# A change to a kernel

A Trainium2 kernel in raw Bass. Each change is traced through the code before it is run; then its result is given, and at the end why.

## The inputs

From the reference program:

~~~python
D_MODEL = 1024
BATCH = 1
SEQ = 512
DEPTH = 1
D_INNER = 2 * D_MODEL
D_ATTN = D_INNER // 2
D_SSM = D_INNER - D_ATTN
SB_HEAD_DIM = 64
SB_HEADS = D_ATTN // SB_HEAD_DIM
SSM_HEAD_DIM = 64
SSM_HEADS = D_SSM // SSM_HEAD_DIM
SSM_GROUPS = 2
SSM_STATE = 128
CONV_WIDTH = 4
SSD_CHUNK = 128
Q_BLOCK = 128
NORM_EPS = 1e-6
D_XBC = D_SSM + 2 * SSM_GROUPS * SSM_STATE
D_PROJ = 4 * D_ATTN + D_XBC + SSM_HEADS + D_SSM
DT_MIN = 1e-3
DT_MAX = 1e-1
DEPTH_2 = 2
N_MIXERS = 2
RWKV_HEAD = 64
RWKV_HEADS = D_MODEL // RWKV_HEAD
DECAY_LORA = 64
AAA_LORA = 64
MV_LORA = 32
GATE_LORA = 160
GN_EPS = 64e-5
N_RWKV_BRANCHES = 6
ATT_HEADS = 16
QK_HEAD = 64
V_HEAD = 64
Q_LORA = 256
KV_LORA = 128
IDX_HEADS = 8
IDX_DIM = 64
TOPK_MAX = 256
DSA_IN = Q_LORA + KV_LORA + IDX_DIM + IDX_HEADS
REL_BUCKETS = 32
REL_MAX_DIST = 128
D_FF = 2816
CONV_W = 3
DN_ALPHA = (2 * DEPTH_2) ** 0.25
DN_BETA = (8 * DEPTH_2) ** -0.25
LN_EPS = 1e-5
_drawn_inputs = setup_inputs
def setup_inputs(seed=0):
    out = dict(first_inputs(seed))
    for name, value in second_inputs(seed + 1).items():
        if name != "x":
            out[name + "_2"] = value
    return out
def setup_inputs(seed=0):
    import zlib
    import numpy as np
    out = dict(_drawn_inputs(seed))
    spreads = {}
    factors = {'conv_b': 6.389,
     'd_skip': 3.56,
     'rwkv_w1_2': 4.648,
     'rwkv_w2_2': 4.692,
     'rwkv_a0_2': 5.624,
     'rwkv_k_k_2': 8.0,
     'rwkv_k_a_2': 4.902,
     'rwkv_lnx_g_2': 8.0,
     'rwkv_lnx_b_2': 8.0,
     'dsa_q_norm_g_2': 8.0,
     'dsa_kv_norm_g_2': 8.0,
     'dsa_kidx_g_2': 8.0,
     'dsa_kidx_b_2': 8.0,
     'ffn_conv_b_2': 6.081}
    for name, (base, spread) in spreads.items():
        noise = np.random.default_rng([zlib.crc32(name.encode()), seed]).standard_normal(out[name].shape)
        drawn = base * np.exp(spread * noise) if base else spread * noise
        out[name] = jnp.asarray(drawn.astype(out[name].dtype))
    for name, factor in factors.items():
        out[name] = (out[name] * factor).astype(out[name].dtype)
    return out
~~~

## The kernel

This version passes the check below. Parts that the changes do not touch are left out, as marked.

~~~python
import numpy as np
import concourse.bass as bass
from concourse import mybir
from contextlib import ExitStack
P = 128
T = 512
D = 1024
KT = D // P
NB = T // P
HD = 64
H = D // HD
D_SSM = 1024
# ... lines 13 to 20 left out
NEG = -1e30
C0 = float(np.exp(-0.5))
BAND = T + P
TAKEN = -3e38
EXP_UP = 1 + 2e-6
SB_W = [T - P * i for i in range(NB)]
SB_AT = [0, 512, 1024, 896]
SB_N = 1280
# ... lines 29 to 42 left out
def square_constants():
# ... lines 44 to 48 left out
    pair = [(p >> (i + 1) == f >> (i + 1)) & (((p >> i) & 1) == 1) & (((f >> i) & 1) == 0) for i in range(6)]
    first_t = (p >> 1 == f >> 1) & ((p & 1) == 0) & ((f & 1) == 1)
    beside = lambda a, b: np.concatenate([np.asarray(a, np.float32), np.asarray(b, np.float32)], axis=1)
    out["lt_le64"] = beside(p < f, p <= f)
    out["first64"] = beside(pair[0], first_t)
    out["ident64"], out["pairs64_0"], out["pairs64_1"], out["pairs64_2"] = (
        beside(p == f, p == f), beside(pair[1], pair[2]), beside(pair[3], pair[4]), beside(pair[5], p == f))
    return np.concatenate([np.asarray(out[m], np.float32) for m in MATS], axis=1)
def late_constant():
    out = np.zeros((P, SB_N), np.float32)
    p, f = np.arange(P)[:, None], np.arange(P)[None, :]
    for i in range(NB):
# ... lines 61 to 67 stand in the diff
    return (np.arange(BUCKETS)[:, None] == b[None, :]).astype(np.float32)
def head_selectors():
    channel, head = np.arange(D)[:, None] // HD, np.arange(H)[None, :]
    one = (channel == head).astype(np.float32)
    return one.reshape(KT, P, H).transpose(1, 0, 2).reshape(P, KT * H), one.T
ORDER = ["xT", "cols", "squares", "late", "bucket1h", "w_ada", "w_q", "w_k", "w_v", "w_in", "w_z", "w_dt", "w_out", "w_rkv", "w_w1", "w_a1",
         "w_g1", "w_w2", "w_a2", "w_g2", "w_o", "d_in", "d_uq", "d_widx", "d_uk", "d_uv", "d_qidx", "d_wo", "rel_bias",
         "up0", "up1", "down0", "down1"]
def program(nc, A, out, stop=None, dump=None):
# ... lines 77 to 85 left out
    def sem(name):
        section.append(nc.alloc_semaphore(name))
        return section[-1]
# ... lines 89 to 92 left out
    with ctx:
        F = [sb(f"act{i}", [P, KT, T]) for i in range(5)]
# ... lines 95 to 97 left out
        small = sb("small", [P, 256])
        mod = sb("mod", [P, 24])
        stat = sb("stat", [P, 2, T])
# ... lines 101 to 117 left out
        PS = ctx.enter_context(nc.psum_tensor("banks", [P, 8, T], f32))
        late = sb("late", [P, SB_N])
        aux = sb("aux", [P, 3584])
        ctx.callback(give_up, 0)
        restore("first")
        def col(name, i):
            return cols[:, COL_AT[name] + i:COL_AT[name] + i + 1]
        def mat(name):
            return squares[:, MAT_AT[name] * P:MAT_AT[name] * P + P]
# ... lines 127 to 129 left out
        def planned(array, n_tiles, k_tiles, n_cols=P):
            for n in n_tiles:
                for k in range(0, k_tiles, 8):
                    w = min(8, k_tiles - k)
                    plan.append((array[n, :, k * n_cols:(k + w) * n_cols], w * n_cols))
# ... lines 135 to 138 left out
        planned(A["w_ada"], range(16, 24), 8)
        planned(A["w_in"], range(20), 8)
        planned(A["w_dt"], range(1), 8, 16)
        planned(A["w_z"], range(8), 8)
        planned(A["w_out"], range(16), 8)
        planned(A["w_rkv"], range(24), 8)
        planned(A["w_w1"], range(1), 8, 64)
        planned(A["w_a1"], range(1), 8, 64)
        planned(A["w_g1"], range(2), 8, 80)
# ... lines 148 to 157 stand in the diff
        weight_loaded = [nc.alloc_semaphore(f"weight_loaded{i}") for i in range(RING)]
        weight_used = nc.alloc_semaphore("weight_used")
        stored = nc.alloc_semaphore("out_stored")
        at = {"issued": 0, "used": 0, "ahead": 0}
        def next_chunk(pe):
            i = at["used"]
            pe.wait_ge(weight_loaded[i % RING], 16 * (i // RING + 1))
            at["used"] += 1
            at["ahead"] = max(0, at["ahead"] - 1)
            return ring[:, i % RING, :]
        def run_stage(*programs):
            with nc.Block() as block:
                @block.tensor
                def _(pe):
                    for p in programs:
                        p["tensor"](pe)
                @block.vector
                def _(dve):
                    for p in programs:
                        p["vector"](dve)
                @block.scalar
                def _(act):
                    for p in programs:
                        p["scalar"](act)
                @block.sync
                def _(sp):
                    stream(sp)
        def gemm_program(name, n_tiles, k_tiles, rhs, evac, n_cols=P, prepare=None, rhs_ready=None):
            per = -(-k_tiles // 8)
            first = at["used"] + at["ahead"]
# ... lines 188 to 223 left out
        def gemm(*args, **kw):
            run_stage(gemm_program(*args, **kw))
        def split_program(name, k_tiles, rhs, evac, prepare=None, rhs_ready=None):
            x_high, x_low, w_high, w_low = open_split(name, 7, 2)
            first = at["used"] + at["ahead"]
# ... lines 229 to 232 left out
            def tensor(pe):
                for k in range(k_tiles):
# ... lines 235 to 238 left out
                    for n in range(8):
                        high, low = (w[:, k % 2, n * P:(n + 1) * P] for w in (w_high, w_low))
# ... lines 241 to 280 left out
        def split_chain(name, *jobs):
            x_high, x_low, w_high, w_low = open_split(name, 7, 2)
            first = at["used"] + at["ahead"]
# ... lines 284 to 289 left out
            def tensor(pe):
                for s, (job, k) in enumerate(steps):
# ... lines 292 to 296 left out
                    for n in range(8):
                        if k == 0 and g:
                            pe.wait_ge(taken, 8 * (g - 1) + n + 1)
                        if job.get("tokens"):
                            left, right = slice(n // 2 * P, (n // 2 + 1) * P), slice(n % 2 * T, (n % 2 + 1) * T)
# ... lines 302 to 304 left out
                        else:
                            high, low = (w[:, s % 2, n * P:(n + 1) * P] for w in (w_high, w_low))
# ... lines 307 to 361 left out
        def stream(sp):
            while at["issued"] < min(len(plan), at["used"] + RING):
                i = at["issued"]
                src, w = plan[i]
                if i >= RING:
                    sp.wait_ge(weight_used, i - RING + 1)
                sp.dma_start(ring[:, i % RING, 0:w], src).then_inc(weight_loaded[i % RING], 16)
                at["issued"] += 1
        def norm_program(name, x, n_tiles, n_channels, eps, gain, write, centered=False, bias=None, scratch=None, turn=0):
            summed, squared, eps_set, fixed = sem(name + "_summed"), sem(name + "_squared"), sem(name + "_eps_set"), sem(name + "_fixed")
            centred, rooted, scaled, shifted = sem(name + "_centred"), sem(name + "_rooted"), sem(name + "_scaled"), sem(name + "_shifted")
# ... lines 373 to 378 left out
                        mm = nc.tensor.matmul(means, mat("ones"), x(i), start=i == 0, stop=i == n_tiles - 1)
# ... lines 380 to 382 left out
                    mm = nc.tensor.matmul(squares_sum, mat("ones"), sq(i), start=i == 0, stop=i == n_tiles - 1)
# ... lines 384 to 420 left out
        def norm(*args, **kw):
            run_stage(norm_program(*args, **kw)[0])
        def loads(name, pairs):
            loaded = sem(name)
            with nc.Block() as block:
                @block.scalar
                def _(act):
                    for dst, src in pairs:
                        act.dma_start(dst, src).then_inc(loaded, 16)
                    act.wait_ge(loaded, 16 * len(pairs))
                @block.sync
                def _(sp):
                    stream(sp)
        def copy_act(dst):
            return lambda eng, n, bank: nc.scalar.copy(dst(n), bank)
        def copy_dve(dst):
            return lambda eng, n, bank: nc.vector.tensor_copy(dst(n), bank)
# ... lines 438 to 444 left out
                    def _(sp):
                        sp.dma_start(dump, ap).then_inc(w, 16)
                        for i in range(RING):
                            sp.wait_ge(weight_loaded[i], 16 * len(range(i, at["issued"], RING)))
                        sp.wait_ge(w, 16)
                raise Stop
        def rows(t):
            return lambda i: t[:, i, :]
# ... lines 453 to 457 left out
        squared, summed, rooted, fixed, eps_set = (sem("norm_in_" + n) for n in ("squared", "summed", "rooted", "fixed", "eps_set"))
        scaled, shifted = sem("norm_in_scaled"), sem("norm_in_shifted")
        root, fix, eps_col, sq = stat[:, 0, :], stat[:, 1, :], small[:, 250:251], F[3]
# ... lines 461 to 470 left out
                mm = nc.tensor.matmul(PS[:, bank, at_col + n:at_col + n + 1], row_of(n), mat("ones")[:, 0:1], start=True, stop=True, skip_group_check=True)
# ... lines 472 to 479 left out
                mm = nc.tensor.matmul(PS[:, 5, :], mat("ones"), sq[:, i, :], start=i == 0, stop=i == KT - 1)
# ... lines 481 to 557 left out
        z_ready, z_copied, size_ready, exped, logged = (sem("sb_" + n) for n in ("z_ready", "z_copied", "size", "exp_done", "log_done"))
# ... lines 559 to 645 left out
                nc.vector.tensor_copy(ident_r, mat("ident")).then_inc(mats_ready, 1)
# ... lines 647 to 704 left out
            def _(sp):
                stream(sp)
        restore("after_sb")
        checkpoint("o", o[:, :, :])
        def conv_program(name, n_tiles, rhs, taps, w_col, b_col, dst, pair_out=None, split=None):
# ... lines 710 to 787 left out
                def _(dve):
                    nc.vector.tensor_tensor(dst, a, b, ALU.mult)
                @block.sync
                def _(sp):
                    stream(sp)
# ... lines 793 to 802 left out
        flat = lambda t: t[:, :, :].rearrange("p a b -> p (a b)")
# ... lines 804 to 809 left out
        first = at["used"]
        with nc.Block() as block:
            @block.tensor
            def _(pe):
                w = next_chunk(pe)
                for b in range(NB):
                    for k in range(8):
                        mm = nc.tensor.matmul(PS[:, 0, b * H:(b + 1) * H], h[:, k, b * P:(b + 1) * P], w[:, k * H:(k + 1) * H], start=k == 0, stop=k == 7)
                mm.then_inc(weight_used, 1)
            @block.scalar
            def _(act):
                nc.scalar.activation(by_block(ea_), over_blocks("a_log"), ACT.Exp).then_inc(dt_act, 1)
                act.wait_ge(dt_step, 2)
                nc.scalar.activation(m_, m_, ACT.Exp).then_inc(dt_act, 1)
                act.wait_ge(dt_act, 2)
                nc.scalar.activation(m_, m_, ACT.Ln, bias=1.0).then_inc(dt_act, 1)
            @block.vector
            def _(dve):
                dve.wait_ge(weight_used, first + 1)
                nc.vector.tensor_tensor(by_block(z_), by_block(PS[:, 0, 0:64]), over_blocks("dt_bias"), ALU.add).then_inc(dt_step, 1)
                dve.wait_ge(dt_step, 1)
                nc.vector.tensor_scalar(m_, z_, 80.0, None, ALU.min).then_inc(dt_step, 1)
                dve.wait_ge(dt_act, 3)
                nc.vector.tensor_tensor(dt_, m_, z_, ALU.max).then_inc(dt_step, 1)
                dve.wait_ge(dt_step, 3)
                nc.vector.scalar_tensor_tensor(out=da_, in0=dt_, scalar=-1.0, in1=ea_, op0=ALU.mult, op1=ALU.mult).then_inc(dt_step, 1)
            @block.sync
            def _(sp):
                stream(sp)
        y = F[5]
        state = sdt[:, 512:1536]
        acum, total, cend, etot = sdt[:, 320:336], sdt[:, 336:352], sdt[:, 352:368], sdt[:, 368:384]
# ... lines 842 to 849 left out
            def _(dve):
                nc.vector.memset(state, 0.0).then_inc(zeroed, 1)
# ... lines 852 to 860 left out
                    nc.tensor.matmul(PS[:, 0, 16:32], mat("ones"), da_c, start=True, stop=True).then_inc(cums, 1)
                    for i in range(8):
                        mm = nc.tensor.transpose(PS[:, 1 + i // 4, i % 4 * P:(i % 4 + 1) * P], xs[:, i, t0:t1], mat("ident"))
# ... lines 864 to 866 left out
                        nc.tensor.transpose(PS[:, 3, g * P:(g + 1) * P], bc[:, g, t0:t1], mat("ident"))
# ... lines 868 to 963 left out
                def _(dve):
                    nc.vector.tensor_tensor(dst[:, :, 1:T], x[:, :, 0:T - 1], x[:, :, 1:T], ALU.subtract)
                    nc.vector.tensor_scalar(dst[:, :, 0:1], x[:, :, 0:1], -1.0, None, ALU.mult)
                @block.sync
                def _(sp):
                    stream(sp)
# ... lines 970 to 976 left out
                def _(pe):
                    for n in range(8):
                        if n >= 4:
                            pe.wait_ge(taken, n - 3)
                        for j, (w, hid) in enumerate(parts):
                            mm = nc.tensor.matmul(PS[:, n % 4, :], w[:, n * P:(n + 1) * P], hid, start=j == 0, stop=j == len(parts) - 1)
                        mm.then_inc(ready, 1)
# ... lines 984 to 989 left out
                    def _(act):
                        run(act)
                else:
                    @block.vector
                    def _(dve):
                        run(dve)
# ... lines 996 to 1047 left out
        key_sums, rooted, inverted, spread, key_unit = sem("key_sums"), sem("key_rooted"), sem("key_inverted"), sem("key_spread"), sem("key_unit")
        restarted, summed, centred, gain_less, k_scaled = sem("restarted"), sem("log_summed"), sem("log_centred"), sem("gain_less"), sem("k_scaled")
# ... lines 1050 to 1167 left out
            def _(dve):
                nc.vector.memset(S_, 0.0).then_inc(s_zero, 1)
# ... lines 1170 to 1180 left out
        with nc.Block() as block:
# ... lines 1182 to 1306 left out
            def _(dve):
                def take_gram(i, n, x):
# ... lines 1309 to 1317 left out
                    bank, dst = (2 * x, with_b[c % 4]) if n in (1, 3) else (2 * x, with_k[c % 4])
# ... lines 1319 to 1403 left out
        with nc.Block() as block:
# ... lines 1405 to 1465 left out
            def _(pool):
                for n in range(8):
                    nc.gpsimd.tensor_scalar(bonus[:, n, :], bonus[:, n, :], col("lnx_b", n), None, ALU.add).then_inc(bonus_shifted, 1)
                for n in range(8):
                    pool.wait_ge(bonus_shifted, n + 1)
                    pool.wait_ge(gn_scaled, n + 1)
                    nc.gpsimd.tensor_tensor(yy[:, n, :], yy[:, n, :], bonus[:, n, :], ALU.add).then_inc(gn_shifted, 1)
            @block.scalar
            def _(act):
                for dst, src, landed in ((of_heads, A["of_heads"], heads_in), (to_heads, A["to_heads"], heads_in),
                                         (g2_[0], A["w_g2"][0:80, :], g2_in), (g2_[1], A["w_g2"][80:160, :], g2_in)):
                    act.dma_start(dst, src).then_inc(landed, 16)
                for n in range(8):
                    act.wait_ge(gn_centred, n + 1)
                    nc.scalar.activation(sq[:, n, :], yy[:, n, :], ACT.Square, scale=HD ** -0.5).then_inc(gn_squared, 1)
                act.wait_ge(weight_used, first_g + 2)
# ... lines 1482 to 1485 left out
                nc.scalar.activation(sums16, PS[0:H, 0, :], ACT.Sqrt, bias=small[0:H, 250:251]).then_inc(gn_rooted, 1)
                for n in range(8):
                    act.wait_ge(gate_out, n + 1)
                    nc.scalar.copy(gate[:, n, :], PS[:, 3 + n % 4, :]).then_inc(gate_moved, 1)
            @block.sync
            def _(sp):
                stream(sp)
        def add_to_x(e, n, b):
            return nc.vector.scalar_tensor_tensor(out=x[:, n, :], in0=x[:, n, :], scalar=ALPHA, in1=b, op0=ALU.mult, op1=ALU.add)
        def layer_norm(layer, which):
            i0 = (2 * layer + which) * 8
            return norm_program(f"ln{layer}{which}", rows(x), 8, D, 1e-5, lambda i: col("ln_g", i0 + i), rows(x), centered=True,
                 bias=lambda i: col("ln_b", i0 + i), scratch=rows(F[3]))
        def ffn(layer):
            hid = lambda i: F[1 + i // 8][:, i % 8, :]
            tile_of = lambda n: n // 2 + n % 2 * FT
            ln, ln_ready = layer_norm(layer, 0)
            parts = open_split(f"up{layer}", 5, KT)
            run_stage(ln, conv_program(f"up{layer}", 2 * FT, None, 3,
                      lambda n, j: col("ffn_conv_w", (layer * 3 + j) * 2 * FT + tile_of(n)),
                      lambda n: col("ffn_conv_b", layer * 2 * FT + tile_of(n)),
                      lambda n: F[4][:, n // 2 % 2, :] if n % 2 else hid(n // 2), pair_out=hid, split=(*parts, rows(x), ln_ready)))
            split_gemm(f"down{layer}", FT, hid, {"dve": add_to_x})
# ... lines 1509 to 1593 stand in the diff
                        act.wait_ge(sc_made, 8 * (b - 1) + i + 1)
# ... lines 1595 to 1602 stand in the diff
                        dve.wait_ge(sc_relu, 8 * (b - 1) + i + 1)
                        wcol = w_idx[:, b * 8 + i:b * 8 + i + 1]
                        if i == 0:
                            nc.vector.tensor_scalar(left(b)[:, 0:n], rel[i][:, 0:n], wcol, None, ALU.mult).then_inc(sc_added, 1)
                        else:
                            dve.wait_ge(sc_added, 9 * (b - 1) + i)
                            nc.vector.scalar_tensor_tensor(out=left(b)[:, 0:n], in0=rel[i][:, 0:n], scalar=wcol, in1=left(b)[:, 0:n],
                                                           op0=ALU.mult, op1=ALU.add).then_inc(sc_added, 1)
                    dve.wait_ge(sc_added, 9 * (b - 1) + 8)
                    nc.vector.tensor_tensor(left(b)[:, b * P:n], left(b)[:, b * P:n], mat("neg_after"), ALU.add).then_inc(sc_added, 1)
                dve.wait_ge(sc_added, 27)
                for k in range(TOPK // 8):
                    for b in range(1, NB):
                        if k:
                            dve.wait_ge(select, 6 * k - 3 + b)
                        nc.vector.max(out=best[:, 8 * b:8 * b + 8], in_=left(b)[:, 0:(b + 1) * P]).then_inc(select, 1)
                    for b in range(1, NB):
                        dve.wait_ge(select, 6 * k + b)
                        nc.vector.match_replace(out=left(b)[:, 0:(b + 1) * P], in_to_replace=best[:, 8 * b:8 * b + 8],
                                                in_values=left(b)[:, 0:(b + 1) * P], imm_value=TAKEN).then_inc(select, 1)
# ... lines 1623 to 1665 stand in the diff
                        pe.wait_ge(pt_moved, hh)
# ... lines 1667 to 1712 stand in the diff
                    nc.vector.tensor_scalar(nmx[:, 4 * p:4 * p + 4], mx[:, 4 * p:4 * p + 4], -1.0, None, ALU.mult).then_inc(negated, 1)
                    dve.wait_ge(exped, 4 * hh + 4)
                    nc.vector.reciprocal(rs[:, 4 * p:4 * p + 4], sm[:, 4 * p:4 * p + 4]).then_inc(inverted, 1)
                    dve.wait_ge(inverted, hh + 1)
# ... lines 1717 to 1756 stand in the diff
        checkpoint("x5", ALL(x))
        with nc.Block() as block:
            @block.sync
            def _(sp):
                sp.dma_start(out, ALL(x)).then_inc(stored, 16)
                sp.wait_ge(stored, 16)
def weight_tiles(w, n_cols=P):
    k, n = w.shape
# ... lines 1765 to 1769 left out
def lay_out(i):
    row = lambda v: np.broadcast_to(v.reshape(1, -1), (P, v.size))
    c = {"c": columns(i["c"]), "b_ada": columns(i["b_ada"]), "norm_in_gain": columns(i["norm_in_gain"]),
# ... lines 1773 to 1779 left out
         "kv_norm_g": columns(i["dsa_kv_norm_g_2"]), "kidx_g": columns(np.tile(i["dsa_kidx_g_2"][0], 2)),
         "kidx_b": columns(np.tile(i["dsa_kidx_b_2"][0], 2)),
         "ffn_conv_w": columns(i["ffn_conv_w_2"]), "ffn_conv_b": columns(i["ffn_conv_b_2"])}
    w_in = i["w_in"][0]
    d_in = i["dsa_w_in_2"][0]
# ... lines 1785 to 1796 left out
         "d_in": weight_tiles(np.concatenate([d_in[:, :384], d_in[:, 384:448], d_in[:, 384:448]], axis=1)),
         "d_widx": weight_tiles(d_in[:, 448:456], 8),
         "d_uq": weight_tiles(i["dsa_w_uq_2"][0]), "d_uk": i["dsa_w_uk_2"][0].reshape(H // 2, P, P).transpose(1, 0, 2).reshape(P, -1),
         "d_uv": i["dsa_w_uv_2"][0].transpose(1, 0, 2).reshape(P, -1), "d_qidx": weight_tiles(i["dsa_w_qidx_2"][0]),
# ... lines 1801 to 1817 left out
~~~

## The check

Each version is built for the chip and then run in the instruction-level simulator with its race detector on. The run must end, and the outputs must be finite and agree with the reference within bounds. A version can fail by a data race, a semaphore race, a deadlock, NaN or inf, wrong values, a read of memory that it has not written, or a refusal by the build. The simulator fills memory that was never written with NaN and refuses most reads of bytes that still belong to an earlier tile.

## Change 1, to the kernel above

~~~diff
--- before.py
+++ after.py
@@ -61,7 +61,7 @@
         out[:, SB_AT[i]:SB_AT[i] + P] = np.where(p >= f, NEG, 0)
     return out
 def bucket_constant():
-    n = np.maximum(T - 1 - np.arange(BAND), 0)
+    n = np.maximum(np.arange(BAND) - (P - 1), 0)
     nf = np.maximum(n, 1).astype(np.float32)
     large = 16 + (np.log(nf / 16) / np.log(128 / 16) * 16).astype(np.int32)
     b = np.where(n < 16, n, np.minimum(large, BUCKETS - 1))
@@ -148,10 +148,11 @@
         planned(A["w_o"], range(8), 8)
         planned(A["up0"], [i + j * FT for i in range(FT) for j in range(2)], 8)
         planned(A["down0"], range(FT), 8)
-        planned(A["d_in"], range(4), 8)
+        planned(A["d_in"], [0, 1, 3], 8)
         planned(A["d_widx"], range(1), 8, 8)
+        planned(A["d_qidx"], range(4), 2)
+        planned(A["d_in"], [2], 8)
         planned(A["d_uq"], range(8), 2)
-        planned(A["d_qidx"], range(4), 2)
         planned(A["d_wo"], range(8), 8)
         planned(A["up1"], [i + j * FT for i in range(FT) for j in range(2)], 8)
         planned(A["down1"], range(FT), 8)
@@ -1509,85 +1510,129 @@
         split_gemm("w_o", 8, rows(yy), {"dve": add_to_x})
         ffn(0)
         end_section()
-        low = F[1]
-        c_q, c_kv, k_idx = rows(low), low[:, 2, :], low[:, 3, :]
+        low, qd, qi, mask = F[1], F[2], F[3], F[4]
+        left = lambda b: F[4][:, 4 + b, :]
+        rel = [F[5][:, i, :] for i in range(8)]
+        toep = [F[6], F[7]]
+        f8 = flat(F[8])
+        uv, uk = f8[:, 0:1024], f8[:, 1024:2048]
+        f8_tile = lambda i: f8[:, 2048 + i * T:2048 + (i + 1) * T]
+        qabs = [low[:, 4 + i, :] for i in range(4)] + [f8_tile(i) for i in range(4)] + [qd[:, i, :] for i in range(8)]
+        sq_q, root_q, fix_q, sq_k, root_k, fix_k = [qd[:, i, :] for i in range(2)], qd[:, 2, :], qd[:, 3, :], qd[:, 4, :], qd[:, 5, :], qd[:, 6, :]
+        var_kv, root_kv, fix_kv, sq_kv = (f8_tile(i) for i in range(4))
+        ckv, k_idx, ckv_rev, ckv_tok = low[:, 2, :], low[:, 3, :], stat[:, 0, :], aux[:, 0:T]
+        oneh, rb, band = aux[0:32, 512:512 + BAND], aux[0:32, 512 + BAND:528 + BAND], aux[0:16, 1280:1280 + BAND]
+        w_idx, best = small[:, 144:176], small[:, 176:208]
+        eps_q, eps_k = small[:, 251:252], small[:, 252:253]
+        band_dram = nc.dram_tensor("band", (H, BAND), f32, kind="Internal")
         ln, ln_ready = layer_norm(0, 1)
-        run_stage(ln, gemm_program("d_in", 4, 8, rows(x), {"act": copy_act(rows(low))}, rhs_ready=ln_ready))
-        w_idx = small[:, 144:176]
-        w_idx_taken = sem("w_idx_taken")
+        rel_bias_in, latent_w_in, band_made, band_taken, band_stored, toep_loaded = (
+            sem(n) for n in ("rel_bias_in", "latent_w_in", "band_made", "band_taken", "band_stored", "toeplitz_loaded"))
+        eps_made, d_in_taken, q_squared, q_summed, q_rooted, q_fixed, q_scaled = (
+            sem(n) for n in ("dsa_eps", "d_in_taken", "q_squared", "q_summed", "q_rooted", "q_fixed", "q_scaled"))
+        k_mean, k_centred, k_squared, k_summed, k_rooted, k_fixed, k_scaled, k_shifted = (
+            sem("kidx_" + n) for n in ("mean", "centred", "squared", "summed", "rooted", "fixed", "scaled", "shifted"))
+        w_idx_taken, qi_taken, qd_taken, sc_made, sc_relu, sc_added, select = (
+            sem(n) for n in ("w_idx_taken", "q_idx_taken", "q_taken", "index_scores_made", "index_relu", "index_added", "selected"))
+        kv_copied, kv_squared, kv_summed, kv_rooted, kv_fixed, kv_turned = (
+            sem("ckv_" + n) for n in ("copied", "squared", "summed", "rooted", "fixed", "reversed"))
+        tok_made, tok_taken, qa_made, qa_moved = sem("ckv_tok_made"), sem("ckv_tok_taken"), sem("absorbed"), sem("absorbed_moved")
         first = at["used"]
+        QI_BANK = [1, 2, 3, 6]
         with nc.Block() as block:
             @block.tensor
             def _(pe):
+                def project(bank, ready=None):
+                    w = next_chunk(pe)
+                    for k in range(8):
+                        if ready:
+                            ready(pe, k)
+                        mm = nc.tensor.matmul(PS[:, bank, :], w[:, k * P:(k + 1) * P], x[:, k, :], start=k == 0, stop=k == 7)
+                    mm.then_inc(weight_used, 1)
+                ln["tensor"](pe)
+                pe.wait_ge(rel_bias_in, 32)
+                nc.tensor.matmul(PS[0:16, 6, :], rb, oneh[:, 0:T], start=True, stop=True)
+                nc.tensor.matmul(PS[0:16, 7, 0:P], rb, oneh[:, T:BAND], start=True, stop=True).then_inc(band_made, 1)
+                project(0, ln_ready)
+                project(1)
+                project(2)
+                pe.wait_ge(band_taken, 1)
+                for i in range(2):
+                    pe.wait_ge(q_squared, i + 1)
+                    mm = nc.tensor.matmul(PS[:, 6, :], mat("ones"), sq_q[i], start=i == 0, stop=i == 1)
+                mm.then_inc(q_summed, 1)
+                pe.wait_ge(d_in_taken, 3)
+                nc.tensor.matmul(PS[:, 7, :], mat("ones"), k_idx, start=True, stop=True).then_inc(k_mean, 1)
                 w = next_chunk(pe)
                 for b in range(NB):
                     for k in range(8):
                         mm = nc.tensor.matmul(PS[:, 0, b * 8:(b + 1) * 8], x[:, k, b * P:(b + 1) * P], w[:, k * 8:(k + 1) * 8], start=k == 0, stop=k == 7)
                 mm.then_inc(weight_used, 1)
-            @block.vector
-            def _(dve):
-                dve.wait_ge(weight_used, first + 1)
-                nc.vector.tensor_scalar(w_idx, PS[:, 0, 0:32], 8 ** -0.5 * 64 ** -0.5, None, ALU.mult).then_inc(w_idx_taken, 1)
-            @block.sync
-            def _(sp):
-                stream(sp)
-        norm("norm_cq", c_q, 2, 256, 1e-6, lambda i: col("q_norm_g", i), c_q, scratch=rows(F[8]))
-        norm("norm_ckv", lambda i: c_kv, 1, P, 1e-6, lambda i: col("kv_norm_g", 0), lambda i: c_kv, scratch=rows(F[8]))
-        norm("norm_kidx", lambda i: k_idx, 1, P, 1e-5, lambda i: col("kidx_g", 0), lambda i: k_idx, centered=True,
-             bias=lambda i: col("kidx_b", 0), scratch=rows(F[8]))
-        qd, qi = F[2], F[3]
-        gemm("d_uq", 8, 2, c_q, {"act": lambda e, n, b: nc.scalar.mul(qd[:, n, :], b, HD ** -0.5)})
-        gemm("d_qidx", 4, 2, c_q, {"dve": copy_dve(rows(qi))})
-        f8 = flat(F[8])
-        uk, uv = f8[:, 0:1024], f8[:, 1024:2048]
-        qabs = [f8[:, 2048 + i * T:2048 + (i + 1) * T] for i in range(2)]
-        lg = [flat(F[3])[:, 1280 + i * SB_N:1280 + (i + 1) * SB_N] for i in range(2)]
-        rb, oneh, band = flat(F[5])[0:32, 0:16], flat(F[5])[0:32, 512:512 + BAND], flat(F[5])[0:16, 2048:2048 + BAND]
-        loads("dsa_loaded", [(rb, A["rel_bias"]), (oneh, A["bucket1h"]), (uk, A["d_uk"]), (uv, A["d_uv"])])
-        band_dram = nc.dram_tensor("band", (H, BAND), f32, kind="Internal")
-        toep = [F[6], F[7]]
-        band_made, band_taken, band_stored, toep_loaded = sem("band_made"), sem("band_taken"), sem("band_stored"), sem("toeplitz_loaded")
-        ckv_tok = aux[:, 0:T]
-        tok_made, tok_taken = sem("ckv_tok_made"), sem("ckv_tok_taken")
-        with nc.Block() as block:
-            @block.tensor
-            def _(pe):
-                nc.tensor.matmul(PS[0:16, 0, :], rb, oneh[:, 0:T], start=True, stop=True)
-                nc.tensor.matmul(PS[0:16, 1, 0:P], rb, oneh[:, T:BAND], start=True, stop=True).then_inc(band_made, 1)
-                for b in range(NB):
-                    mm = nc.tensor.transpose(PS[:, 2, b * P:(b + 1) * P], low[:, 2, b * P:(b + 1) * P], mat("ident"))
-                mm.then_inc(tok_made, 1)
-            @block.scalar
-            def _(act):
-                act.wait_ge(band_made, 1)
-                nc.scalar.copy(band, PS[0:16, 0:2, :].rearrange("p a b -> p (a b)")[:, 0:BAND]).then_inc(band_taken, 1)
-                act.wait_ge(tok_made, 1)
-                nc.scalar.copy(ckv_tok, PS[:, 2, :]).then_inc(tok_taken, 1)
-            @block.sync
-            def _(sp):
-                sp.wait_ge(band_taken, 1)
-                sp.dma_start(band_dram.ap(), band).then_inc(band_stored, 16)
-                sp.wait_ge(band_stored, 16)
-                for i in range(2):
-                    src = bass.AP(band_dram, i * 8 * BAND, [[1, P], [BAND, 8], [1, T]])
-                    sp.dma_start(toep[i][:, :, :], src).then_inc(toep_loaded, 16)
-                stream(sp)
-        mask, left = F[4], lambda b: F[4][:, 4 + b, :]
-        best = small[:, 176:208]
-        rel = [F[5][:, i, :] for i in range(8)]
-        sc_made, sc_relu, sc_added, select = sem("index_scores_made"), sem("index_relu"), sem("index_added"), sem("selected")
-        with nc.Block() as block:
-            @block.tensor
-            def _(pe):
+                pe.wait_ge(k_squared, 1)
+                nc.tensor.matmul(PS[:, 4, :], mat("ones"), sq_k, start=True, stop=True).then_inc(k_summed, 1)
+                for i in range(4):
+                    w = next_chunk(pe)
+                    for k in range(2):
+                        if i == 0:
+                            pe.wait_ge(q_scaled, k + 1)
+                        mm = nc.tensor.matmul(PS[:, QI_BANK[i], :], w[:, k * P:(k + 1) * P], low[:, k, :], start=k == 0, stop=k == 1)
+                    mm.then_inc(weight_used, 1)
+                pe.wait_ge(w_idx_taken, 1)
+                pe.wait_ge(k_shifted, 1)
+                pe.wait_ge(qi_taken, 4)
                 for b in range(1, NB):
                     n = (b + 1) * P
                     for i in range(8):
                         half_p = slice(i % 2 * HD, (i % 2 + 1) * HD)
                         if b > 1:
                             pe.wait_ge(sc_relu, 8 * (b - 2) + i + 1)
-                        nc.tensor.matmul(PS[:, i, 0:n], qi[half_p, i // 2, b * P:(b + 1) * P], low[half_p, 3, 0:n], start=True, stop=True).then_inc(sc_made, 1)
+                        nc.tensor.matmul(PS[:, i, 0:n], qi[half_p, i // 2, b * P:(b + 1) * P], k_idx[half_p, 0:n], start=True, stop=True).then_inc(sc_made, 1)
+                pe.wait_ge(sc_relu, 17)
+                project(0)
+                for n in range(8):
+                    w = next_chunk(pe)
+                    if n < 6:
+                        pe.wait_ge(sc_relu, 16 + n + 3)
+                    else:
+                        pe.wait_ge(qd_taken, n - 5)
+                    for k in range(2):
+                        mm = nc.tensor.matmul(PS[:, 2 + n % 6, :], w[:, k * P:(k + 1) * P], low[:, k, :], start=k == 0, stop=k == 1)
+                    mm.then_inc(weight_used, 1)
+                pe.wait_ge(kv_squared, 1)
+                nc.tensor.matmul(PS[:, 1, :], mat("ones"), sq_kv, start=True, stop=True).then_inc(kv_summed, 1)
+                pe.wait_ge(qd_taken, 8)
+                pe.wait_ge(latent_w_in, 32)
+                for i in range(8):
+                    if i >= 3:
+                        pe.wait_ge(qa_moved, 2 * i - 4)
+                    for j in range(2):
+                        half_p = slice(j * HD, (j + 1) * HD)
+                        nc.tensor.matmul(PS[:, 2 + 2 * (i % 3) + j, :], uk[half_p, i * P:(i + 1) * P], qd[half_p, i, :], start=True, stop=True).then_inc(qa_made, 1)
+                pe.wait_ge(kv_turned, 1)
+                for b in range(NB):
+                    mm = nc.tensor.transpose(PS[:, 0, b * P:(b + 1) * P], ckv_rev[:, T - (b + 1) * P:T - b * P], mat("ident"))
+                mm.then_inc(tok_made, 1)
             @block.scalar
             def _(act):
+                ln["scalar"](act)
+                act.wait_ge(band_made, 1)
+                nc.scalar.copy(band, PS[0:16, 6:8, :].rearrange("p a b -> p (a b)")[:, 0:BAND]).then_inc(band_taken, 1)
+                for i in range(2):
+                    act.wait_ge(weight_used, first + i + 1)
+                    nc.scalar.activation(sq_q[i], PS[:, i, :], ACT.Square, scale=256 ** -0.5).then_inc(q_squared, 1)
+                act.wait_ge(eps_made, 2)
+                act.wait_ge(q_summed, 1)
+                nc.scalar.activation(root_q, PS[:, 6, :], ACT.Abs_reciprocal_sqrt, bias=eps_q).then_inc(q_rooted, 1)
+                act.wait_ge(k_centred, 1)
+                nc.scalar.activation(sq_k, k_idx, ACT.Square, scale=P ** -0.5).then_inc(k_squared, 1)
+                act.wait_ge(k_summed, 1)
+                nc.scalar.activation(root_k, PS[:, 4, :], ACT.Abs_reciprocal_sqrt, bias=eps_k).then_inc(k_rooted, 1)
+                for i in range(4):
+                    if i == 1:
+                        act.wait_ge(k_scaled, 1)
+                        nc.scalar.activation(k_idx, k_idx, ACT.Identity, bias=col("kidx_b", 0)).then_inc(k_shifted, 1)
+                    act.wait_ge(weight_used, first + 5 + i)
+                    nc.scalar.copy(qi[:, i, :], PS[:, QI_BANK[i], :]).then_inc(qi_taken, 1)
                 for b in range(1, NB):
                     n = (b + 1) * P
                     for i in range(8):
@@ -1595,8 +1640,51 @@
                         if b > 1:
                             act.wait_ge(sc_added, 9 * (b - 2) + i + 1)
                         nc.scalar.activation(rel[i][:, 0:n], PS[:, i, 0:n], ACT.Relu).then_inc(sc_relu, 1)
+                act.wait_ge(weight_used, first + 9)
+                nc.scalar.activation(sq_kv, PS[:, 0, :], ACT.Square, scale=P ** -0.5).then_inc(kv_squared, 1)
+                nc.scalar.copy(ckv, PS[:, 0, :]).then_inc(kv_copied, 1)
+                for n in range(8):
+                    act.wait_ge(weight_used, first + 10 + n)
+                    nc.scalar.mul(qd[:, n, :], PS[:, 2 + n % 6, :], HD ** -0.5).then_inc(qd_taken, 1)
+                act.wait_ge(kv_summed, 1)
+                nc.scalar.activation(root_kv, PS[:, 1, :], ACT.Abs_reciprocal_sqrt, bias=eps_q).then_inc(kv_rooted, 1)
+                nc.scalar.activation(var_kv, PS[:, 1, :], ACT.Identity, bias=eps_q).then_inc(kv_rooted, 1)
+                for i in range(8):
+                    if i == 4:
+                        act.wait_ge(kv_fixed, 5)
+                        nc.scalar.mul(ckv_rev[:, ::-1], ckv, col("kv_norm_g", 0)).then_inc(kv_turned, 1)
+                    act.wait_ge(qa_made, 2 * i + 2)
+                    for j in range(2):
+                        nc.scalar.copy(qabs[2 * i + j], PS[:, 2 + 2 * (i % 3) + j, :]).then_inc(qa_moved, 1)
+                act.wait_ge(tok_made, 1)
+                nc.scalar.copy(ckv_tok, PS[:, 0, :]).then_inc(tok_taken, 1)
             @block.vector
             def _(dve):
+                nc.vector.memset(eps_q, 1e-6).then_inc(eps_made, 1)
+                nc.vector.memset(eps_k, 1e-5).then_inc(eps_made, 1)
+                ln["vector"](dve)
+                def inverse_root(total, eps, root, fix, rooted, fixed):
+                    dve.wait_ge(rooted, 1)
+                    nc.vector.scalar_tensor_tensor(out=fix, in0=total, scalar=eps, in1=root, op0=ALU.add, op1=ALU.mult).then_inc(fixed, 1)
+                    dve.wait_ge(fixed, 1)
+                    nc.vector.scalar_tensor_tensor(out=fix, in0=fix, scalar=-0.5, in1=root, op0=ALU.mult, op1=ALU.mult).then_inc(fixed, 1)
+                    dve.wait_ge(fixed, 2)
+                    nc.vector.scalar_tensor_tensor(out=root, in0=fix, scalar=1.5, in1=root, op0=ALU.add, op1=ALU.mult).then_inc(fixed, 1)
+                    dve.wait_ge(fixed, 3)
+                for n, dst in enumerate((low[:, 0, :], low[:, 1, :], k_idx)):
+                    dve.wait_ge(weight_used, first + n + 1)
+                    nc.vector.tensor_copy(dst, PS[:, n, :]).then_inc(d_in_taken, 1)
+                dve.wait_ge(k_mean, 1)
+                nc.vector.scalar_tensor_tensor(out=k_idx, in0=PS[:, 7, :], scalar=-1.0 / P, in1=k_idx, op0=ALU.mult, op1=ALU.add).then_inc(k_centred, 1)
+                inverse_root(PS[:, 6, :], eps_q, root_q, fix_q, q_rooted, q_fixed)
+                for i in range(2):
+                    nc.vector.scalar_tensor_tensor(out=low[:, i, :], in0=low[:, i, :], scalar=col("q_norm_g", i), in1=root_q,
+                                                   op0=ALU.mult, op1=ALU.mult).then_inc(q_scaled, 1)
+                dve.wait_ge(weight_used, first + 4)
+                nc.vector.tensor_scalar(w_idx, PS[:, 0, 0:32], 8 ** -0.5 * 64 ** -0.5, None, ALU.mult).then_inc(w_idx_taken, 1)
+                inverse_root(PS[:, 4, :], eps_k, root_k, fix_k, k_rooted, k_fixed)
+                nc.vector.scalar_tensor_tensor(out=k_idx, in0=k_idx, scalar=col("kidx_g", 0), in1=root_k, op0=ALU.mult, op1=ALU.mult).then_inc(k_scaled, 1)
+                dve.wait_ge(w_idx_taken, 1)
                 for b in range(1, NB):
                     n = (b + 1) * P
                     for i in range(8):
@@ -1623,43 +1711,57 @@
                 dve.wait_ge(select, 6 * (TOPK // 8))
                 for b in range(1, NB):
                     n = (b + 1) * P
-                    nc.vector.tensor_scalar(mask[:, b, 0:n], left(b)[:, 0:n], TAKEN / 2, NEG, ALU.is_ge, ALU.mult).then_inc(select, 1)
-                nc.vector.tensor_copy(mask[:, 0, 0:P], mat("neg_after")).then_inc(select, 1)
+                    nc.vector.tensor_scalar(mask[:, b, 0:n][:, ::-1], left(b)[:, 0:n], TAKEN / 2, NEG, ALU.is_ge, ALU.mult).then_inc(select, 1)
+                nc.vector.tensor_copy(mask[:, 0, 0:P][:, ::-1], mat("neg_after")).then_inc(select, 1)
+            @block.gpsimd
+            def _(pool):
+                pool.wait_ge(kv_rooted, 2)
+                nc.gpsimd.tensor_tensor(fix_kv, var_kv, root_kv, ALU.mult).then_inc(kv_fixed, 1)
+                pool.wait_ge(kv_fixed, 1)
+                nc.gpsimd.tensor_tensor(fix_kv, fix_kv, root_kv, ALU.mult).then_inc(kv_fixed, 1)
+                pool.wait_ge(kv_fixed, 2)
+                nc.gpsimd.tensor_scalar(fix_kv, fix_kv, -0.5, 1.5, ALU.mult, ALU.add).then_inc(kv_fixed, 1)
+                pool.wait_ge(kv_fixed, 3)
+                nc.gpsimd.tensor_tensor(root_kv, fix_kv, root_kv, ALU.mult).then_inc(kv_fixed, 1)
+                pool.wait_ge(kv_fixed, 4)
+                pool.wait_ge(kv_copied, 1)
+                nc.gpsimd.tensor_tensor(ckv, ckv, root_kv, ALU.mult).then_inc(kv_fixed, 1)
             @block.sync
             def _(sp):
+                for dst, src, landed in ((rb, A["rel_bias"], rel_bias_in), (oneh, A["bucket1h"], rel_bias_in),
+                                         (uk, A["d_uk"], latent_w_in), (uv, A["d_uv"], latent_w_in)):
+                    sp.dma_start(dst, src).then_inc(landed, 16)
+                sp.wait_ge(band_taken, 1)
+                sp.dma_start(band_dram.ap(), band).then_inc(band_stored, 16)
+                sp.wait_ge(band_stored, 16)
+                for i in range(2):
+                    src = bass.AP(band_dram, i * 8 * BAND, [[1, P], [BAND, 8], [1, T]])
+                    sp.dma_start(toep[i][:, :, :], src).then_inc(toep_loaded, 16)
+                stream(sp)
                 sp.wait_ge(toep_loaded, 32)
         LG_BANK = [(2, 0), (3, 0), (2, P), (4, 0)]
         L_AT = [0, P, 3 * P, 6 * P]
         att = F[5]
-        pt_ = aux[:, T:T + SB_N]
-        olat = aux[:, 1792:2304]
-        mx, sm = small[:, 208:216], small[:, 216:224]
-        nmx, rs = small[:, 224:232], small[:, 232:240]
-        names = ["qabs_made", "qabs_moved", "logits_made", "masked", "negated", "exped", "inverted", "scaled", "turned",
+        lg = [flat(F[3])[:, SB_N:2 * SB_N], flat(F[3])[:, 2 * SB_N:3 * SB_N], flat(F[4])[:, 2048:2048 + SB_N]]
+        biased = [late[:, 0:SB_N], aux[:, 2304:3584]]
+        pt_ = [aux[:, T:T + SB_N], flat(F[3])[:, 0:SB_N]]
+        olat = [aux[:, 1792:2304], f8[:, 1024:1536]]
+        mx, sm = small[:, 176:192], small[:, 192:208]
+        nmx, rs = small[:, 208:224], small[:, 224:240]
+        names = ["biased", "logits_made", "masked", "negated", "exped", "inverted", "scaled", "turned",
                  "turned_moved", "olat_made", "olat_moved", "o_made", "o_moved"]
-        (qa_made, qa_moved, lg_made, lg_masked, negated, exped, inverted, scaled, pt_made, pt_moved, ol_made, ol_moved,
+        (bias_made, lg_made, lg_masked, negated, exped, inverted, scaled, pt_made, pt_moved, ol_made, ol_moved,
          oo_made, oo_moved) = (sem("dsa_" + n) for n in names)
         with nc.Block() as block:
             @block.tensor
             def _(pe):
-                def absorb(hh):
-                    half_p = slice(hh % 2 * HD, (hh % 2 + 1) * HD)
-                    if hh:
-                        pe.wait_ge(qa_moved, hh)
-                    if hh >= 4:
-                        pe.wait_ge(oo_moved, hh - 3)
-                    nc.tensor.matmul(PS[:, 0, :], uk[half_p, hh // 2 * P:(hh // 2 + 1) * P], qd[half_p, hh // 2, :], start=True, stop=True).then_inc(qa_made, 1)
                 def logits(hh):
-                    pe.wait_ge(qa_moved, hh + 1)
                     if hh:
                         pe.wait_ge(lg_masked, 4 * hh)
                     for b in range(NB):
                         n = (b + 1) * P
                         bank, at0 = LG_BANK[b]
-                        dst = PS[:, bank, at0:at0 + n]
-                        nc.tensor.matmul(dst, qabs[hh % 2][:, b * P:(b + 1) * P], low[:, 2, 0:n], start=True, stop=False)
-                        mm = nc.tensor.matmul(dst, mat("flip"), toep[hh // 8][:, hh % 8, T - n:T], start=False, stop=True)
-                    mm.then_inc(lg_made, 1)
+                        nc.tensor.matmul(PS[:, bank, at0:at0 + n], qabs[hh][:, b * P:(b + 1) * P], ckv_rev[:, T - n:T], start=True, stop=True).then_inc(lg_made, 1)
                 def turn(hh):
                     pe.wait_ge(scaled, 4 * hh + 4)
                     if hh:
@@ -1667,46 +1769,47 @@
                     for i in range(NB):
                         for b in range(i, NB):
                             at0 = SB_AT[i] + (b - i) * P
-                            mm = nc.tensor.transpose(PS[:, 5 + at0 // T, at0 % T:at0 % T + P], lg[hh % 2][:, L_AT[b] + i * P:L_AT[b] + (i + 1) * P], mat("ident"))
+                            mm = nc.tensor.transpose(PS[:, 5 + at0 // T, at0 % T:at0 % T + P], lg[hh % 3][:, L_AT[b] + (b - i) * P:L_AT[b] + (b - i + 1) * P], mat("ident"))
                     mm.then_inc(pt_made, 1)
                 def latent(hh):
                     pe.wait_ge(pt_moved, hh + 1)
                     if hh:
                         pe.wait_ge(ol_moved, hh)
                     for i in range(NB):
-                        mm = nc.tensor.matmul(PS[:, 1, i * P:T], ckv_tok[:, i * P:(i + 1) * P], pt_[:, SB_AT[i]:SB_AT[i] + SB_W[i]],
+                        mm = nc.tensor.matmul(PS[:, 1, i * P:T], ckv_tok[:, i * P:(i + 1) * P], pt_[hh % 2][:, SB_AT[i]:SB_AT[i] + SB_W[i]],
                                               start=i == 0, stop=i == NB - 1)
                     mm.then_inc(ol_made, 1)
-                def values(hh):
-                    pe.wait_ge(ol_moved, hh + 1)
-                    pe.wait_ge(qa_moved, min(hh + 4, H))
-                    half_p = slice(hh % 2 * HD, (hh % 2 + 1) * HD)
-                    nc.tensor.matmul(PS[half_p, 0, :], uv[:, hh * HD:(hh + 1) * HD], olat, start=True, stop=True).then_inc(oo_made, 1)
-                absorb(0)
-                absorb(1)
+                def values(pair):
+                    pe.wait_ge(ol_moved, 2 * pair + 2)
+                    if pair:
+                        pe.wait_ge(oo_moved, pair)
+                    for j in range(2):
+                        hh = 2 * pair + j
+                        nc.tensor.matmul(PS[j * HD:(j + 1) * HD, 0, :], uv[:, hh * HD:(hh + 1) * HD], olat[j], start=True, stop=True, skip_group_check=True).then_inc(oo_made, 1)
                 logits(0)
+                logits(1)
                 for hh in range(H + 1):
                     if hh + 2 < H:
-                        absorb(hh + 2)
-                    if hh + 1 < H:
-                        logits(hh + 1)
+                        logits(hh + 2)
                     if hh < H:
                         turn(hh)
+                    if hh >= 3 and hh % 2:
+                        values((hh - 3) // 2)
                     if hh:
-                        values(hh - 1)
-                    if hh < H:
-                        latent(hh)
+                        latent(hh - 1)
+                values(H // 2 - 1)
             @block.vector
             def _(dve):
                 for hh in range(H):
-                    p = hh % 2
-                    dve.wait_ge(lg_made, hh + 1)
-                    if hh >= 2:
-                        dve.wait_ge(pt_made, hh - 1)
+                    p = hh % 3
+                    if hh >= 3:
+                        dve.wait_ge(pt_made, hh - 2)
                     for b in range(NB):
                         n = (b + 1) * P
                         bank, at0 = LG_BANK[b]
-                        nc.vector.tensor_tensor_reduce(out=lg[p][:, L_AT[b]:L_AT[b] + n], in0=PS[:, bank, at0:at0 + n], in1=mask[:, b, 0:n],
+                        dve.wait_ge(bias_made, 4 * hh + b + 1)
+                        dve.wait_ge(lg_made, 4 * hh + b + 1)
+                        nc.vector.tensor_tensor_reduce(out=lg[p][:, L_AT[b]:L_AT[b] + n], in0=PS[:, bank, at0:at0 + n], in1=biased[hh % 2][:, L_AT[b]:L_AT[b] + n],
                                                        scale=1.0, scalar=-3e38, op0=ALU.add, op1=ALU.max,
                                                        accum_out=mx[:, 4 * p + b:4 * p + b + 1]).then_inc(lg_masked, 1)
                     dve.wait_ge(lg_masked, 4 * hh + 4)
@@ -1717,40 +1820,47 @@
                     for b in range(NB):
                         part = lg[p][:, L_AT[b]:L_AT[b] + (b + 1) * P]
                         nc.vector.tensor_scalar(part, part, rs[:, 4 * p + b:4 * p + b + 1], None, ALU.mult).then_inc(scaled, 1)
+            @block.gpsimd
+            def _(pool):
+                for hh in range(H):
+                    if hh >= 2:
+                        pool.wait_ge(lg_masked, 4 * (hh - 1))
+                    for b in range(NB):
+                        n = (b + 1) * P
+                        nc.gpsimd.tensor_tensor(biased[hh % 2][:, L_AT[b]:L_AT[b] + n], toep[hh // 8][:, hh % 8, 0:n], mask[:, b, 0:n], ALU.add).then_inc(bias_made, 1)
             @block.scalar
             def _(act):
-                def absorbed(hh):
-                    act.wait_ge(qa_made, hh + 1)
-                    if hh >= 2:
-                        act.wait_ge(lg_made, hh - 1)
-                    nc.scalar.copy(qabs[hh % 2], PS[:, 0, :]).then_inc(qa_moved, 1)
                 def exps(hh):
-                    p = hh % 2
+                    p = hh % 3
                     act.wait_ge(negated, hh + 1)
                     for b in range(NB):
                         part = lg[p][:, L_AT[b]:L_AT[b] + (b + 1) * P]
                         nc.scalar.activation(part, part, ACT.Exp, bias=nmx[:, 4 * p + b:4 * p + b + 1],
                                              accum_out=sm[:, 4 * p + b:4 * p + b + 1]).then_inc(exped, 1)
-                absorbed(0)
-                absorbed(1)
+                def gather(pair):
+                    act.wait_ge(oo_made, 2 * pair + 2)
+                    nc.scalar.copy(att[:, pair, :], PS[:, 0, :]).then_inc(oo_moved, 1)
                 exps(0)
+                exps(1)
                 for hh in range(H + 1):
-                    if hh + 2 < H:
-                        absorbed(hh + 2)
                     if hh < H:
                         act.wait_ge(pt_made, hh + 1)
-                        if hh:
-                            act.wait_ge(ol_made, hh)
-                        nc.scalar.copy(pt_, PS[:, 5:8, :].rearrange("p a b -> p (a b)")[:, 0:SB_N]).then_inc(pt_moved, 1)
+                        if hh >= 2:
+                            act.wait_ge(ol_made, hh - 1)
+                        nc.scalar.copy(pt_[hh % 2], PS[:, 5:8, :].rearrange("p a b -> p (a b)")[:, 0:SB_N]).then_inc(pt_moved, 1)
+                    if hh >= 3 and hh % 2:
+                        gather((hh - 3) // 2)
+                    if hh + 2 < H:
+                        exps(hh + 2)
                     if hh:
-                        act.wait_ge(oo_made, hh)
-                        half_p = slice((hh - 1) % 2 * HD, ((hh - 1) % 2 + 1) * HD)
-                        nc.scalar.copy(att[half_p, (hh - 1) // 2, :], PS[half_p, 0, :]).then_inc(oo_moved, 1)
-                    if hh + 1 < H:
-                        exps(hh + 1)
-                    if hh < H:
-                        act.wait_ge(ol_made, hh + 1)
-                        nc.scalar.copy(olat, PS[:, 1, :]).then_inc(ol_moved, 1)
+                        act.wait_ge(ol_made, hh)
+                        if hh >= 3:
+                            act.wait_ge(oo_made, 2 * ((hh - 1) // 2))
+                        nc.scalar.copy(olat[(hh - 1) % 2], PS[:, 1, :]).then_inc(ol_moved, 1)
+                gather(H // 2 - 1)
+            @block.sync
+            def _(sp):
+                stream(sp)
         split_gemm("d_wo", 8, rows(att), {"dve": add_to_x})
         ffn(1)
         run_stage(layer_norm(1, 1)[0])
~~~

### Trace

1. The hunks, in order.
- `bucket_constant`: distance becomes `np.arange(BAND) - (P - 1)`.
- `plan`: `d_in` goes as [0,1,3], then `d_widx`, `d_qidx`, `d_in` [2], `d_uq`.
- The projection blocks merge into one block with `ln`. It touches F[1]–F[8], `stat`, `aux`, `small` 144:253, all eight banks and about 30 new semaphores.
- Index scoring: `k_idx` feeds the matmuls. ACT gains the kv, q and `qabs` work.
- DVE gains the norms, and `mask` is written reversed.
- GpSimd gains a five-instruction kv chain (`kv_fixed`); SP gains the loads.
- Attention: three `lg`, two `biased`, two `pt_`, two `olat`, and `lg_made` per block. `flip` is dropped and GpSimd adds the bias. `values` works in pairs.

2. Reversal. Does the bias still meet its key? `toep[q][h][j] = band[q+j]`, with distance q+j-127. For block b, reversed column j is key n-1-j with n=(b+1)·128, so the distance is q+128b-key, which is right. `ckv_rev[:, T-n:T]` column j is ckv column n-1-j, the same key. In `turn`, columns (b-i)·P+r are keys (i+1)·P-1-r. `ckv_tok` block i is the transpose of `ckv_rev[:, T-(i+1)P:T-iP]`, whose row r is the same key. The mask is written through `[:, ::-1]`. All agree.

3. Chunk order. With `first` as base, PE takes chunks 1,2,3 (d_in 0,1,3), 4 (widx), 5–8 (qidx), 9 (d_in 2) and 10–17 (uq). ACT waits `first+1`, `first+2`, `first+5+i`, `first+9`, `first+10+n`; DVE waits `first+n+1` and `first+4`. These match the plan. SP streams after `band_taken`, which needs only `rel_bias_in` and ACT's `ln`; no cycle shows.

4. Banks at the start of the merged block. After `project(0)`, `weight_used` reaches first+1. ACT then runs `activation(sq_q[i], PS[:, i, :], ACT.Square...)` for i=0, and DVE runs `tensor_copy(dst, PS[:, n, :])` for n=0, on the same wait. Does anything keep the two reads of bank 0 apart? No semaphore runs between them. The Trainium skill's PSUM page says ScalarE and VectorE reads of one bank and quadrant at the same time collide, reads against reads included. Whether they coincide depends on when each engine arrives. This is a possible conflict.

5. Other bank reuse there. Bank 0 for `w_idx` follows `d_in_taken` 3, and q_squared 2 was waited earlier, so both old reads are done. Bank 6 for qi[3] follows `q_scaled`, after both readers of the q sum. Bank 4 for scores follows `k_shifted`, after both readers of the k sum. The uq chunks wait `sc_relu` 16+n+3 for bank 2+n, and n=0 needs 19, the third relu of b=3. These close.

6. `qabs` storage. The list gives qabs[0..3]=low[4..7], qabs[4..7]=f8_tile(0..3), qabs[8..15]=qd[0..7]. For qd: i=7 writes qd[6] and qd[7] after `qa_made` 16, when both reads of qd[7] are done. i=4 writes qd[0] and qd[1], read at i=0. This closes.

7. The f8 tiles are also `var_kv, root_kv, fix_kv, sq_kv = (f8_tile(i) for i in range(4))`. Who still reads them when qabs[4] is written? ACT writes root_kv and var_kv (`kv_rooted` 2), then enters the i loop:
- i=0: waits qa_made 2, writes low[4], low[5].
- i=1: waits qa_made 4, writes low[6], low[7].
- i=2: waits qa_made 6, writes qabs[4]=f8_tile(0)=`var_kv` and qabs[5]=f8_tile(1)=`root_kv`.
- i=3: waits qa_made 8, writes f8_tile(2)=`fix_kv` and f8_tile(3).
- i=4: only here comes `act.wait_ge(kv_fixed, 5)`.

GpSimd, from `kv_rooted` 2, reads var_kv and root_kv, then fix_kv and root_kv, then rewrites root_kv, and in its fifth instruction reads `root_kv` for `ckv`.

8. Could another semaphore order them? PE's `qa_made` 6 needs `qd_taken` 8, `latent_w_in` 32 and the `qa_moved` counts; none comes from GpSimd. `kv_fixed` is waited only by GpSimd itself and by ACT at i=4. PE's `kv_turned` wait comes after all absorb matmuls. So ACT's writes to tiles 0, 1 and 2 at i=2 and i=3 have no order against GpSimd's reads and writes of them. By rough time, four ACT copies of 512 columns precede i=2, near 0.6 µs each by the skill's ScalarE formula, while GpSimd has five dependent 512-column instructions. The overlap is real, and if root_kv is replaced early ckv is wrong as well. A data race is found.

9. Attention storage. lg[0]=F3 1280:2560, lg[1]=F3 2560:3840, lg[2]=F4 2048:3328, pt_[1]=F3 0:1280. qi and left(b) are dead by then. olat[1] covers uk, dead after absorb. `aux` holds 0:512, 512:1792, 1792:2304, 2304:3584, disjoint. mx, sm, nmx, rs take 12 of 16 columns each. This closes.

10. Logits banks. `LG_BANK = [(2, 0), (3, 0), (2, P), (4, 0)]`, and each matmul now increments `lg_made`. For hh=0, b=0 writes bank 2 columns 0:128 and gives lg_made 1. DVE waits `lg_made >= 1`, then reads bank 2 columns 0:128. PE goes on through b=1 (bank 3) to b=2, which writes bank 2 columns 128:512; its last wait was before b=0, on `lg_masked` of the previous head. Does DVE wait for 3 before its b=0 read? No: `dve.wait_ge(lg_made, 4 * hh + b + 1)` gives 1. The skill's PSUM page names disjoint columns of one bank as colliding. The former code incremented once after the last matmul, which kept DVE off until all were written. A second unordered pair.

11. Deadlock in the head loop. At hh=3 PE runs logits(5) (lg_masked 20), turn(3), values(0) (ol_moved 2, given by ACT at its loop 2), latent(2). ACT at loop 3 does the pt copy, gather(0), exps(5), olat. DVE head 4 needs pt_made 2 and, before it, exps(3) from ACT loop 1. Everything needed comes earlier; the last trip, values(7) after latent(15), needs ol_moved 16, given at ACT loop 16. No cycle.

12. Ranking. Indices, plan and waits for progress are sound. Met earliest is the possible same-bank read of step 4; certain by lack of ordering is the var_kv/root_kv/fix_kv overwrite of steps 7–8, and step 10 adds a bank conflict. Wrong values could follow, but the race detector should report first. The forecast is a data race.

Verdict before the run: it fails with a data race (chance of passing: 4 in 100).

### Result

The version failed with a data race.

~~~text
PsumBankConflict: PSUM bank conflict (core 0): Activation READ(banks) and the earlier DVE READ(banks) both use PSUM bank 0, partitions 0-31, and nothing orders them: the earlier instruction is DVE instruction #1123 and engine Activation is only synchronized with DVE instructions through #1122.
Prior Instruction I-15003 : DVE TensorCopy wait:S[weight_used]>=196 out=[dt.float32@act1_set:[[4096, 128], [1, 512]]] in=[dt.float32@banks_set:[[4096, 128], [1, 512]]]  update:S[d_in_taken]++1
Current Instruction I-14839 : ACT Activation wait:S[weight_used]>=196 out=[dt.float32@act2_set:[[4096, 128], [1, 512]]] in=[dt.float32@banks_set:[[4096, 128], [1, 512]], 0, 0.0625, 0] func=ActivationFunctionType.Square  update:S[q_squared]++1
~~~

## Trying a fix

Step 4 found this: ACT's `sq_q[0]` read and DVE's `TensorCopy` #1123, both released by `weight_used` 196, read bank 0 unordered; ACT knows DVE only through #1122. The `d_in_taken` count supplies order. Steps 7–8 and 10 name two more open pairs, closed here too.

~~~diff
--- before.py
+++ after.py
@@ -1619,5 +1619,5 @@
                 nc.scalar.copy(band, PS[0:16, 6:8, :].rearrange("p a b -> p (a b)")[:, 0:BAND]).then_inc(band_taken, 1)
                 for i in range(2):
-                    act.wait_ge(weight_used, first + i + 1)
+                    act.wait_ge(d_in_taken, i + 1)
                     nc.scalar.activation(sq_q[i], PS[:, i, :], ACT.Square, scale=256 ** -0.5).then_inc(q_squared, 1)
                 act.wait_ge(eps_made, 2)
@@ -1651,5 +1651,5 @@
                 nc.scalar.activation(var_kv, PS[:, 1, :], ACT.Identity, bias=eps_q).then_inc(kv_rooted, 1)
                 for i in range(8):
-                    if i == 4:
+                    if i == 2:
                         act.wait_ge(kv_fixed, 5)
                         nc.scalar.mul(ckv_rev[:, ::-1], ckv, col("kv_norm_g", 0)).then_inc(kv_turned, 1)
@@ -1809,5 +1809,5 @@
                         bank, at0 = LG_BANK[b]
                         dve.wait_ge(bias_made, 4 * hh + b + 1)
-                        dve.wait_ge(lg_made, 4 * hh + b + 1)
+                        dve.wait_ge(lg_made, 4 * hh + max(b, 2) + 1)
                         nc.vector.tensor_tensor_reduce(out=lg[p][:, L_AT[b]:L_AT[b] + n], in0=PS[:, bank, at0:at0 + n], in1=biased[hh % 2][:, L_AT[b]:L_AT[b] + n],
                                                        scale=1.0, scalar=-3e38, op0=ALU.add, op1=ALU.max,
~~~

`d_in_taken` i+1 puts each ACT square after DVE's read of that bank. `kv_fixed` 5 at i=2 precedes every overwrite of GpSimd's tiles, and GpSimd needs only earlier ACT work. `lg_made` 4·hh+3 keeps DVE off bank 2 until both logits blocks are written. PE reaches these counts without waiting on the held reads, so no cycle appears. Left-out norm banks and later stages remain a modest risk. Chance of passing: 83 in 100.

The patched version passed the check.

The run confirms the patched version passes in the simulator; it was not run on a chip. The patch cures the fault. The three hunks were run together, so none is proven alone. The forecast says "PE reaches these counts", but DVE raises `d_in_taken` and GpSimd raises `kv_fixed`; only `lg_made` is PE's. Given up are ACT's square beside the DVE copy of its bank, DVE's block 0 beside the logits matmuls of blocks 1 and 2, DVE's block 1 beside that of block 2, and ACT's `qabs` copies at i=2 and i=3 beside the GpSimd chain.

## Why change 1 failed

The rule that decides the case is on the Trainium skill's PSUM page: two engines on one bank and quadrant must be ordered, two reads included. Before the change only ACT evacuated the `d_in` banks, through `copy_act(rows(low))`, and the norm of `c_q` ran in a later stage on the copy in `low`.

A chip can be harmed: that page measured ScalarE and VectorE reads of one bank raising `PSUM_COLLISION` and returning wrong data when they overlap. Whether these two would overlap in time is not run.

The trace in hindsight. The forecast was right, and step 4 decided it by naming the reported pair. Step 12 called that pair merely "possible" and the step 7 overwrite "certain by lack of ordering"; both pairs lack any ordering alike, and the result settles that the detector reports the step 4 pair. Step 10 has a slip that leaves its finding standing: at hh=0, the head it follows, `if hh:` skips the `lg_masked` wait, so PE has no wait there at all. The overwrite of steps 7–8 was not reported by any run; the patched version orders it by `kv_fixed` 5 at i=2. The step 10 conflict was not reported either; there `max(b, 2)` makes DVE wait for both bank 2 matmuls. Step 8's times were rough estimates, so its words "The overlap is real" are not shown; the missing order is. Step 8 also says that `qa_made` 6 needs the `qa_moved` counts, but `if i >= 3:` skips that wait for the matmuls that give it. Step 6 says that qd[0] and qd[1] are read at i=0; qd[1] is read at i=1, and `qa_made` 10, waited at i=4, covers both. Step 3 says that `band_taken` needs only `rel_bias_in` and ACT's `ln`; it also needs PE's `ln["tensor"](pe)`, which comes before `band_made`. These slips leave the findings of their steps standing.

To carry over. When two engines use the same PSUM bank and quadrant, check that something orders the two accesses; two reads conflict as well, and so do accesses to different columns. A semaphore count that releases both engines does not order one against the other.
